# A change to a kernel

A Trainium2 kernel in raw Bass. Each change is traced through the code before it is run; then its result is given, and at the end why.

## The inputs

From the reference program:

~~~python
D_MODEL = 1024
BATCH = 1
SEQ = 256
DEPTH = 2
N_MIXERS = 2
N_CONV_LAYERS = (DEPTH + 1) // 2
N_ATTN_LAYERS = DEPTH // 2
N_HEADS = 16
HEAD_DIM = D_MODEL // N_HEADS
MOBA_BLOCK = 256
MOBA_TOP_K = 3
Q_CHUNK = 64
CONV_WIDTH = 31
D_FF = 4 * D_MODEL
N_MOD = 6
EPS = 1e-6
GRID_W = 64
CTX_LEN = 256
CHUNK = 128
A_WIDTH = 2 * D_MODEL
A_GROUPS = 8
A_GW = A_WIDTH // A_GROUPS
HEAD_DIM_2 = 64
N_HEADS_2 = D_MODEL // HEAD_DIM_2
N_KV_HEADS = N_HEADS_2 // 4
GQA_GROUP = N_HEADS_2 // N_KV_HEADS
B_WIDTH = N_HEADS_2 * HEAD_DIM_2
KV_WIDTH = N_KV_HEADS * HEAD_DIM_2
WINDOW = 128
ATT_BLOCK = 128
BAND = ATT_BLOCK + 2 * WINDOW
ROPE_AXIS_DIM = HEAD_DIM_2 // 2
ROPE_BASE = 10000.0
LN_EPS = 1e-5
NEG_INF = -1e30
_drawn_inputs = setup_inputs
def setup_inputs(seed=0):
    out = dict(first_inputs(seed))
    for name, value in second_inputs(seed + 1).items():
        if name != "x":
            out[name + "_2"] = value
    return out
def setup_inputs(seed=0):
    import zlib
    import numpy as np
    out = dict(_drawn_inputs(seed))
    spreads = {}
    factors = {'conv_b_in': 8.0,
     'conv_dw_b': 7.645,
     'conv_ln_b': 8.0,
     'conv_b_out': 8.0,
     'attn_q_norm_g': 8.0,
     'attn_k_norm_g': 6.382,
     'ctx_2': 8.0,
     'c_ctx_2': 4.108,
     'ada_b_2': 8.0,
     'ln_b_2': 4.027,
     'a_ln_g_2': 8.0,
     'a_ln_b_2': 8.0,
     'a_b_s_2': 8.0,
     'b_w_in_2': 2.703,
     'b_sink_2': 64.0,
     'b_w_out_2': 2.768}
    for name, (base, spread) in spreads.items():
        noise = np.random.default_rng([zlib.crc32(name.encode()), seed]).standard_normal(out[name].shape)
        drawn = base * np.exp(spread * noise) if base else spread * noise
        out[name] = __import__('jax').numpy.asarray(drawn.astype(out[name].dtype))
    for name, factor in factors.items():
        out[name] = (out[name] * factor).astype(out[name].dtype)
    return out
~~~

## The kernel

This version passes the check below. Parts that the changes do not touch are left out, as marked.

~~~python
import math
from contextlib import ExitStack
import numpy as np
import concourse.bass as bass
from concourse import mybir
P = 128
D = 1024
KT = D // P
T = 256
UC = 256
UNIT = KT * UC
RING = 4
SPLITS = 2
PAIRS = 3
# ... lines 15 to 36 left out
UNITS = []
# ... lines 38 to 41 left out
MLP0 = len(UNITS)
UNITS += mlp_units(0)
QKV = len(UNITS)
UNITS += [("q", j) for j in range(4)] + [("k", j) for j in range(4)] + [("v", j) for j in range(4)]
WO = len(UNITS)
UNITS += [("wo", j) for j in range(4)]
MLP1 = len(UNITS)
# ... lines 49 to 57 left out
MIX_B = len(UNITS)
UNITS += [("b_q", j) for j in range(4)] + [("b_z", 0), ("b_z", 1), ("b_k", 0)]
UNITS += [("b_z", 2), ("b_z", 3), ("b_v", 0)]
B_OUT = len(UNITS)
# ... lines 62 to 102 left out
LAST_CHUNK = {c[1]: n for n, c in enumerate(STREAM) if c[0] == "mod"}
SHIFT_AT = [WHERE[s] + RING for s in (2, 4, 6, 8)]
BLOCK_2 = VEC[2, 0, 0]
COND_2_AT = STREAM.index(("mod", BLOCK_2, 0))
# ... lines 107 to 110 left out
        return 8 if (layer, part) == (1, 1) else 2
    return 2 if part in (1, 4) or (layer == 0 and part == 2) else 1
MOD_DONE = [sum(mod_ops(i) for i in range(vi + 1)) for vi in range(len(VECTORS))]
# ... lines 114 to 127 stand in the diff
XU_WO = XU_MLP0 + 32
XU_MLP1 = XU_WO + 8
XU_A = XU_MLP1 + 32
XU_B = XU_A + 32
SET = [KT * i for i in range(12)]
FIRST_OF_SET = {0: 0, CONV_OUT: 1, MLP0: 2, QKV: 3, WO: 4, MLP1: 5, MIX_A: 7, MIX_B: 8, B_OUT: 10}
AHEAD = {MLP0 + 1: 1, QKV + 1: 0, MLP1 + 1: 1}
LAST = [MLP0 - 1, QKV - 1, MLP1 - 1]
KEEP_BUSY = {0: 6, CONV_OUT: 16, MLP0: 2, QKV: 2, MLP1: 2, MIX_B: 8}
BY_TOKEN = (2, 3, 4)
LAST_UPDATE = {}
for _first, _norm in ((CONV_OUT, 2), (QKV - 4, 3), (WO, 4), (MIX_B - 4, 5), (B_OUT, 7)):
# ... lines 140 to 165 left out
def f_index(w):
    return sum(1 for u in UNITS[:w] if u[0] == "w1")
def head_of(k, off):
    return 4 * (2 * (k // 4) + off) + k % 4
def build(nc, stream, cols_in, cond_in, const_in, x_in, ctx_in, ws_in, bs_in, out):
    with ExitStack() as ctx:
        def sb(name, shape, dt=F32):
            return ctx.enter_context(nc.sbuf_tensor(name, shape, dt))
        def sem(name):
            return ctx.enter_context(nc.semaphore(name))
        raw = sb("raw", [P, RING, UNIT])
        w_hi = sb("w_hi", [P, SPLITS, KT, UC], F32R)
# ... lines 178 to 187 stand in the diff
        dot = sb("dot", [P, 2, 2, KT])
        EV = sb("EV", [P, 2, 2 * T])
        WS = sb("WS", [P, 8, P])
        BS = sb("BS", [P, 8, P])
        SM = sb("SM", [P, 2, 2 * T])
        RR = sb("RR", [P, 2, P])
        col = sb("col", [P, NCOL])
        con = sb("con", [P, RESIDENT])
        half_b = sb("half_b", [P, 24])
        GX = sb("GX", [P, 1024])
        gqk = sb("gqk", [P, 1])
        neg_sink = sb("neg_sink", [P, HEADS])
        gain3 = sb("gain3", [P, 2, KT])
        shift3 = sb("shift3", [P, 2, KT])
        mod1 = sb("mod1", [P, 12, KT])
        mod2 = sb("mod2", [P, 6, 2, KT])
        gate_b = sb("gate_b", [P, KT])
        rows = sb("rows", [P, 3, T])
        bst = sb("bst", [P, 4, 8, 6])
        mv = sb("mv", [P, 4, 2])
        vr = sb("vr", [P, 4])
        token_rs = sb("token_rs", [P, 2])
# ... lines 210 to 215 stand in the diff
            return rows[:, 0, :], rows[:, 1, :], rows[:, 2, :], misc[:, 0, :]
        ident = con[:, CONST["ident"]:CONST["ident"] + P]
# ... lines 218 to 235 left out
        Q = V[:, 0:2048].rearrange("p (k t) -> p k t", k=KT)
        K1 = V[:, 2048:4096].rearrange("p (k t) -> p k t", k=KT)
# ... lines 238 to 245 left out
        ROPED = [(Q[:, 2 * j:2 * j + 2, :], Q_hi[:, 2 * j:2 * j + 2, :], Q_lo[:, 2 * j:2 * j + 2, :])
# ... lines 247 to 279 left out
        unit_done = sem("unit_done")
# ... lines 281 to 296 left out
        h_scaled = sem("h_scaled")
        h_final = sem("h_final")
# ... lines 299 to 305 stand in the diff
        u_shifted = [sem(f"u_shifted{b}") for b in range(2)]
        conv_summed = sem("conv_summed")
# ... lines 308 to 314 left out
        f_hi = sem("f_hi")
        f_sq = sem("f_sq")
        f_lo = sem("f_lo")
# ... lines 318 to 376 left out
        def tiles(w, n):
            return pair(w).rearrange("p (i t) -> p i t", i=2)[:, :, 0:n]
        A_OUT_2 = UNITS.index(("a_out", 1, 0))
        @block.sync
        def _(sp):
# ... lines 382 to 384 left out
            for n in range(NS):
# ... lines 386 to 388 left out
                if n in SHIFT_AT:
                    j = SHIFT_AT.index(n)
                    sp.wait_ge(drained["dve"], DRAINED[2 * j + 1][1])
# ... lines 392 to 398 left out
                if n == 1:
                    sp.dma_start(X[:, :, :], x_in).then_inc(x_loaded, 16)
# ... lines 401 to 424 left out
        def _(act):
            A = nc.scalar.activation
            def split_hi(w):
                n = WHERE[w]
                act.wait_ge(slot_loaded[n % RING], 16 * (n // RING + 1))
                if w >= SPLITS:
                    act.wait_ge(unit_done, w - 4 if w in AHEAD else w - SPLITS + 1)
                A(halves(w)[0].rearrange("p k c -> p (k c)"), raw[:, n % RING, :],
                  ACT.Copy).then_inc(weight_hi, 1)
            def squares(n, src, dst, ready, tiles_=range(KT)):
                for k in tiles_:
                    ready(k)
                    A(dst[:, k, :], src[:, k, :], ACT.Square).then_inc(sq_ready, 1)
# ... lines 438 to 445 left out
            def biased_hi(n, s, bias, src=H, c=0, first=None, which=range(KT)):
                first = 8 * n if first is None else first
                for k in which:
                    act.wait_ge(h_scaled, first + k + 1)
                    A(XH[:, k, c:c + T], src[:, k, :], ACT.Identity, bias=bias(k))\
                        .then_inc(acts_hi, 1)
            def modulated_hi(m, src, c, which):
                for k in which:
                    A(XH[:, k, c:c + T], src[:, k, :], ACT.Identity, bias=mod2[:, 0, m, k:k + 1],
                      scale=mod2[:, 1, m, k:k + 1]).then_inc(acts_hi, 1)
            def shift_copies(j):
                act.wait_ge(drained["dve"], DRAINED[2 * j + 1][1])
# ... lines 458 to 464 left out
            def conv_copy(j):
                act.wait_ge(conv_summed, j + 1)
# ... lines 467 to 478 stand in the diff
                e = EV[:, w % 2, :]
                if kind == "conv_g":
                    j = u[1]
                    for i in range(2):
                        if j >= 1:
                            act.wait_ge(drained["dve"], DRAINED[w - 2][1])
                        A(EV[:, j % 2, i * T:(i + 1) * T], tiles(w, T)[:, i, :], ACT.Tanh,
                          bias=half_b[:, 2 * j + i:2 * j + i + 1], scale=0.5).then_inc(gate_tanh, 1)
                elif kind == "conv_out":
                    j = u[1]
                    act.wait_ge(mod_step, MOD_DONE[2])
                    if j < 2:
                        act.wait_ge(drained["dve"], DRAINED[CONV_OUT - 1][1])
                    for i in range(2):
                        k = 2 * j + i
                        if j >= 2:
                            act.wait_ge(x_updated, XU_CONV + 2 * (j - 1))
                        if w in LAST and i == 1:
                            act.wait_ge(unit_done, w + 1)
                        ins = A(e[:, i * T:(i + 1) * T], tiles(w, T)[:, i, :], ACT.Identity,
                                bias=gate_b[:, k:k + 1], scale=mod1[:, 2, k:k + 1])
                        ins.then_inc(y_ready, 1)
                elif kind == "w1":
                    f = f_index(w)
# ... lines 503 to 518 stand in the diff
                      pair(w)[:, 0:2 * UC].rearrange("p (t c) -> p t c", t=2), ACT.Copy)\
                        .then_inc(drained["act"], 1)
                elif kind == "a_v":
                    j = u[1]
                    A(VA[:, :, UC * j:UC * (j + 1)], pair(w).rearrange("p (t c) -> p t c", t=4),
                      ACT.Gelu_apprx_tanh).then_inc(drained["act"], 1)
# ... lines 525 to 527 left out
                elif kind == "a_u":
# ... lines 529 to 531 left out
                    A(GU[j % 2], pair(w), ACT.Gelu_apprx_tanh).then_inc(drained["act"], 1)
                elif kind == "a_z":
# ... lines 534 to 538 left out
                    if j == 4:
                        act.wait_ge(unit_done, UNITS.index(("a_out", 0, 3)) + 1)
                    A(G_hi[:, 2 * (j % 4):2 * (j % 4) + 2, :], GU[j % 2].rearrange("p (i t) -> p i t", i=2),
                      ACT.Copy).then_inc(g_hi, 1)
                elif kind == "b_k":
                    A(K2[:, :, :], tiles(w, 2 * T), ACT.Copy).then_inc(drained["act"], 1)
                elif kind == "b_v":
                    A(V2[:, :, :], pair(w).rearrange("p (t c) -> p t c", t=4), ACT.Copy)\
                        .then_inc(drained["act"], 1)
                elif kind == "b_q":
                    j = u[1]
                    A(Q[:, 2 * j:2 * j + 2, :], tiles(w, T), ACT.Copy).then_inc(drained["act"], 1)
                elif kind == "b_z":
                    j = u[1]
                    if j >= 2:
                        act.wait_ge(drained["dve"], DRAINED[UNITS.index(("b_z", j - 2))][1])
# ... lines 555 to 559 left out
                if n in (2, 3, 4):
                    squares(n, X, H, lambda k: act.wait_ge(x_updated, LAST_XU[n] + k + 1),
# ... lines 562 to 571 left out
            def attention_1():
                for p in range(KT + 5):
# ... lines 574 to 588 left out
                    if p >= 4 and p < KT + 4:
                        k = p - 4
                        act.wait_ge(alibi_out, k + 1)
                        A(XH[:, k, 0:T], misc[:, k % 2, 0:T], ACT.Copy).then_inc(acts_hi, 1)
            def roped_tiles_hi(a, b):
                for n in range(a, b):
                    src, hi, _ = ROPED[n]
                    act.wait_ge(roped, 3 * (n + 1))
                    A(hi, src, ACT.Copy).then_inc(roped_hi, 1)
            def attention_2():
                roped_tiles_hi(4, 5)
                for p in range(HEADS + 5):
# ... lines 601 to 613 left out
                    if p >= 6 and p % 2 == 0:
                        k = (p - 6) // 2
                        act.wait_ge(o_gated, k + 1)
                        A(XH[:, k, 0:T], H[:, k, :], ACT.Copy).then_inc(acts_hi, 1)
            def boundary(n):
                if n in (MLP0, QKV, MLP1):
                    i, s, shift = {MLP0: (2, 2, 3), QKV: (3, 3, 6), MLP1: (4, 5, 9)}[n]
                    rstd(i)
                    act.wait_ge(unit_done, n)
# ... lines 623 to 625 left out
                elif n == CONV_OUT:
# ... lines 627 to 630 left out
                    for k in range(KT + 2):
# ... lines 632 to 635 left out
                        if k >= 2:
                            act.wait_ge(silu_step, 2 * (k - 2) + 2)
                            A(XH[:, k - 2, 0:T], TS[:, k - 2, :], ACT.Copy).then_inc(acts_hi, 1)
                elif n == WO:
                    attention_1()
                elif n == MIX_A:
                    act.wait_ge(row_sums, 1)
                    act.wait_ge(f_lo, 32)
# ... lines 644 to 646 left out
                    A(X[:, :, :], X[:, :, :], ACT.Copy, scale=ALPHA).then_inc(x_scaled, 1)
                elif n == MIX_B:
                    squares(5, X, H, lambda k: act.wait_ge(centred, 8 + k + 1))
# ... lines 650 to 656 left out
            A(half_b[:, 0:8], cl("conv_b_in", 8, 8), ACT.Copy, scale=0.5).then_inc(half_ready, 1)
            A(half_b[:, 8:16], cl("conv_ln_b", 0, 8), ACT.Copy, scale=0.5).then_inc(half_ready, 1)
            A(half_b[:, 16:24], cl("ln_b_2", 0, 8), ACT.Copy, scale=ALPHA).then_inc(half_ready, 1)
            act.wait_ge(half_ready, 3)
            act.wait_ge(x_loaded, 16)
            squares(0, X, H, lambda k: None)
            rstd(0)
            for s in range(NW + 2):
                if s - 1 == A_OUT_2 or s >= 2 and UNITS[s - 2][0] == "conv_g":
                    drain(s - 2)
# ... lines 667 to 670 left out
                if s + 2 in AHEAD:
                    split_hi(s + 2)
                if s + 1 in AHEAD:
# ... lines 674 to 680 stand in the diff
                if s in (5, 7):
                    conv_copy((s - 5) // 2)
                if s == COND_2_UNIT - 3:
                    act.wait_ge(cond_loaded, 32)
                    A(cond_t, cond_2, ACT.Tanh, scale=0.5).then_inc(cond_tanh, 1)
                if s == MIX_B + 2:
                    squares(6, C, H2, lambda k: act.wait_ge(centred, 16 + k + 1))
                if s == MIX_B + 3:
                    rstd(6)
                if s in (MIX_B + 7, MIX_B + 8):
                    for k in range(4 * (s - (MIX_B + 7)), 4 * (s - (MIX_B + 6))):
                        act.wait_ge(x_restored, k + 1)
                        A(X[:, k, :], X[:, k, :], ACT.Identity, bias=half_b[:, 16 + k:17 + k],
                          scale=ALPHA).then_inc(x_scaled, 1)
                if s in (MIX_B + 4, MIX_B + 5):
                    a = 4 * (s - (MIX_B + 4))
# ... lines 697 to 701 left out
                if s == CTX_AT + 4:
                    act.wait_ge(acts_lo, SET[7])
                    A(C[:, :, :], C[:, :, :], ACT.Copy, scale=ALPHA).then_inc(x_scaled, 1)
                    act.wait_ge(unit_done, UNITS.index(("w1", 1, 3, 3)) + 1)
                if 0 <= s - (CTX_AT + 4) < 4:
                    j = s - (CTX_AT + 4)
                    act.wait_ge(x_updated, XU_A - 8 + 2 * (j + 1))
# ... lines 709 to 711 left out
            squares(7, X, H, lambda k: act.wait_ge(centred, 24 + k + 1))
# ... lines 713 to 742 left out
        def _(dve):
            vec = nc.vector
            stt, ts, tt = vec.scalar_tensor_tensor, vec.tensor_scalar, vec.tensor_tensor
            count = {"x": 0, "mod": 0, "dots": 0}
            def split_lo(w):
                n = WHERE[w]
                hi, lo = halves(w)
# ... lines 750 to 752 left out
                if w in AHEAD:
                    assert WHERE[w] == WHERE[w - 1] + 1
                    ins.then_inc(ahead_split, 1)
                    dve.wait_ge(ahead_split, sorted(AHEAD).index(w) + 1)
                else:
                    ins.then_inc(unit_consumed, 2 if w + 1 in AHEAD else 1)
            def sigmoid_cond(part, t):
                dve.wait_ge(cond_tanh, part)
                ts(t, t, 0.5, 0.5, ALU.mult, ALU.add).then_inc(cond_ready, 1)
                dve.wait_ge(cond_ready, 2 * part - 1)
            def silu_cond(part, dst, c, t):
                tt(dst, t, c, ALU.mult).then_inc(cond_ready, 1)
# ... lines 765 to 826 left out
            def update_x(ins_of):
                if count["x"] >= 1:
                    dve.wait_ge(x_updated, max(1, count["x"] - 7))
                ins_of().then_inc(x_updated, 1)
                count["x"] += 1
            def centre(n, src):
# ... lines 833 to 837 left out
                for k in range(KT):
                    tt(src[:, k, :], src[:, k, :], mu, ALU.subtract).then_inc(centred, 1)
            def variance(n, eps):
# ... lines 841 to 846 left out
                ts(var, bank, 1.0 / D, eps, ALU.mult, ALU.add).then_inc(var_prep, 1)
# ... lines 848 to 858 left out
            def scale_and_split(n, s, src, dst, gain, bias, c=0, a=0, b=KT):
# ... lines 860 to 862 left out
                for k in range(a, b + 1):
                    if k < b:
                        scale_tile(n, k, src, dst, gain)
                    if k >= a + 1:
                        dve.wait_ge(acts_hi, SET[s] + k)
                        stt(out=XL[:, k - 1, c:c + T], in0=dst[:, k - 1, :], scalar=bias(k - 1),
                            in1=XH[:, k - 1, c:c + T].bitcast(F32), op0=ALU.add, op1=ALU.subtract)\
                            .then_inc(acts_lo, 1)
            def modulate_and_split(s, m, src, c, first, a):
                for k in range(a, a + 3):
                    if k < a + 2:
                        ts(H[:, k, :], src[:, k, :], mod2[:, 1, m, k:k + 1],
                           mod2[:, 0, m, k:k + 1], ALU.mult, ALU.add).then_inc(h_scaled, 1)
                    if k >= a + 1:
                        dve.wait_ge(h_scaled, first + k)
# ... lines 878 to 883 stand in the diff
                if kind == "conv_a":
                    return
                e = EV[:, w % 2, :]
                ei = e.rearrange("p (i t) -> p i t", i=2)
                if kind == "conv_g":
                    j = u[1]
                    g = EV[:, j % 2, :]
                    dve.wait_ge(gate_tanh, 2 * (j + 1))
                    ts(g, g, 0.5, 0.5, ALU.mult, ALU.add).then_inc(gate_half, 1)
                    dve.wait_ge(gate_half, j + 1)
                    for i in range(2):
                        k = 2 * j + i
                        ins = stt(out=U[:, k, PAD:PAD + T], in0=tiles(w - 1, T)[:, i, :],
                                  scalar=cl("conv_b_in", k), in1=g[:, i * T:(i + 1) * T],
                                  op0=ALU.add, op1=ALU.mult)
                    ins.then_inc(drained["dve"], 1)
                elif kind == "conv_out":
                    j = u[1]
                    for i in range(2):
                        k = 2 * j + i
                        dve.wait_ge(y_ready, k + 1)
                        update_x(lambda: tt(X[:, k, :], X[:, k, :], e[:, i * T:(i + 1) * T],
                                                  ALU.add))
                elif kind == "w1":
                    f = f_index(w)
# ... lines 909 to 911 left out
                    tt(fl, ei, fh.bitcast(F32), ALU.subtract).then_inc(f_lo, 1)
                elif kind in ("w2", "wo", "b_out"):
                    gate = {"w2": (1, u[1], 5), "wo": (1, 1, 2), "b_out": (2, 1, 2)}[kind]
                    dve.wait_ge(mod_step, MOD_DONE[VEC[gate]])
# ... lines 916 to 922 stand in the diff
                        if kind == "w2":
                            g = mod1[:, 6 * u[1] + 5, k:k + 1]
                        elif kind == "wo":
                            g = mod1[:, 8, k:k + 1]
# ... lines 927 to 940 stand in the diff
                    if j == 7:
                        norm_values()
                elif kind == "a_u":
                    if u[1]:
                        mix_values(u[1])
                elif kind == "a_z":
# ... lines 947 to 949 left out
                elif kind == "a_out":
                    half, j = u[1], u[2]
                    dve.wait_ge(mod_step, MOD_DONE[VEC[2, 0, 2]])
                    dve.wait_ge(unit_done, w + 1)
                    dve.wait_ge(x_scaled, 2)
                    for m, buf in enumerate((X, C)):
# ... lines 956 to 961 left out
                elif kind == "b_z":
                    j = u[1]
                    e = EV[:, j % 2, :]
                    ei = e.rearrange("p (i t) -> p i t", i=2)
                    dve.wait_ge(z_tanh, j + 1)
                    ts(e, e, 0.5, 0.5, ALU.mult, ALU.add).then_inc(z_half, 1)
                    dve.wait_ge(z_half, j + 1)
                    tt(SZ[:, 2 * j:2 * j + 2, :], tiles(w, T), ei, ALU.mult)\
                        .then_inc(drained["dve"], 1)
# ... lines 971 to 975 left out
            def rope(bank, dst, index):
                dve.wait_ge(tables_loaded, 32)
                dve.wait_ge(turned, index + 1)
# ... lines 979 to 983 left out
                tt(dst, dst, c2, ALU.mult).then_inc(roped, 1)
                dve.wait_ge(roped, 3 * index + 2)
                tt(dst, dst, r, ALU.add).then_inc(roped, 1)
                dve.wait_ge(roped, 3 * index + 3)
            def roped_tiles_lo(a, b):
                for n in range(a, b):
                    src, hi, lo = ROPED[n]
                    dve.wait_ge(roped_hi, n + 1)
                    tt(lo, src, hi.bitcast(F32), ALU.subtract).then_inc(roped_lo, 1)
            def qk_norm(w):
                if w == QKV + 4:
                    dve.wait_ge(q_sum, 1)
                    ts(rq, misc[0:HEADS, 0, 0:T], 1.0 / DH, EPS, ALU.mult, ALU.add).then_inc(q_prep, 1)
# ... lines 997 to 1001 left out
                if w in (QKV + 6, QKV + 7):
                    for b in range(2):
                        n = 2 * (w - (QKV + 6)) + b
                        dve.wait_ge(q_spread, n + 1)
                        dst = Q[:, 2 * n:2 * n + 2, :]
                        tt(dst, dst, misc[:, b, :].rearrange("p (i t) -> p i t", i=2), ALU.mult)\
                            .then_inc(q_final, 1)
                if w == QKV + 8:
                    dve.wait_ge(k_sum, 1)
                    ts(rk, misc[0:HEADS, 0, 0:T], 1.0 / DH, EPS, ALU.mult, ALU.add).then_inc(k_prep, 1)
                    dve.wait_ge(k_prep, 1)
                    vec.reciprocal(rk, rk).then_inc(k_prep, 1)
                if w in (QKV + 9, QKV + 10):
                    for b in range(2):
                        n = 2 * (w - (QKV + 9)) + b
                        dve.wait_ge(k_spread, n + 1)
                        dst = K1[:, 2 * n:2 * n + 2, :]
# ... lines 1019 to 1021 left out
            def norm_values():
# ... lines 1023 to 1026 left out
                ts(vr[:, :], mv[:, :, 1], LN_EPS, None, ALU.add).then_inc(v_prep, 1)
# ... lines 1028 to 1033 left out
            def mix_values(j):
                n = 7 * j
                for i in range(2):
                    stt(out=RR[:, i, :], in0=RSB[:, j, :], scalar=cl("a_ln_b", 2 * j + i),
                        in1=BS[:, j, :], op0=ALU.mult, op1=ALU.add).then_inc(g_dve, 1)
                dve.wait_ge(g_dve, n + 2)
                dve.wait_ge(mixed, j + 1)
                for i in range(2):
                    stt(out=SM[:, i, :].rearrange("p (c q) -> p c q", c=4),
                        in0=misc[:, i, :].rearrange("p (c q) -> p c q", c=4),
                        scalar=cl("a_ln_g", 2 * j + i),
                        in1=RR[:, i, :].unsqueeze(1).broadcast_to([P, 4, P]),
# ... lines 1046 to 1052 stand in the diff
                n = 7 * j
                g = GU[j % 2]
                dve.wait_ge(g_act, j + 1)
                ts(TZ, TZ, 0.5, 0.5, ALU.mult, ALU.add).then_inc(g_dve, 1)
                dve.wait_ge(g_dve, n + 6)
                tt(TZ, pair(w), TZ, ALU.mult).then_inc(drained["dve"], 1)
                dve.wait_ge(drained["dve"], DRAINED[w][1])
                tt(g, g, TZ, ALU.mult).then_inc(g_dve, 1)
# ... lines 1061 to 1063 left out
                tt(G_lo[:, k:k + 2, :], g.rearrange("p (i t) -> p i t", i=2),
# ... lines 1065 to 1094 left out
            def attention_2():
                dve.wait_ge(sink_negated, 1)
                for p in range(HEADS + 5):
# ... lines 1098 to 1117 left out
                    if p >= 5 and p % 2 == 1:
                        k = (p - 5) // 2
                        dve.wait_ge(pair_out, 2 * (k + 1))
                        tt(H[:, k, :], misc[:, k % 2, 0:T], SZ[:, k, :], ALU.mult).then_inc(o_gated, 1)
# ... lines 1122 to 1126 left out
            def boundary(n):
# ... lines 1128 to 1134 left out
                elif n == CONV_OUT:
# ... lines 1136 to 1138 left out
                    for k in range(KT + 3):
                        if k < KT:
                            scale_tile(1, k, CV, H, lambda k: cl("conv_ln_g", k))
                        if 1 <= k < KT + 1:
# ... lines 1143 to 1147 left out
                            stt(out=TS[:, i, :], in0=H[:, i, :], scalar=cl("conv_ln_b", i),
                                in1=TS[:, i, :], op0=ALU.add, op1=ALU.mult).then_inc(silu_step, 1)
# ... lines 1150 to 1168 left out
            tt(gqk[:, :], cl("qn_g"), cl("kn_g"), ALU.mult).then_inc(gqk_ready, 1)
            dve.wait_ge(gqk_ready, 1)
            at = 0
            for s in range(NW + 2):
                early = s - 1 == A_OUT_2 or s > 1 and (s - 1 in FIRST_OF_SET or UNITS[s - 2][0] == "conv_g")
                if early:
                    drain(s - 2)
# ... lines 1176 to 1183 left out
                    if s not in AHEAD:
                        split_lo(s)
                    at += 2 if s in BESIDE else 1
# ... lines 1187 to 1194 stand in the diff
                    build_blocks((s - 2) // 2)
                if s in BESIDE:
                    dots(BESIDE[s], (1,))
# ... lines 1198 to 1202 left out
                if s == MIX_B + 2:
                    centre(6, C)
                if s == MIX_B + 3:
                    variance(6, LN_EPS)
                if s in (MIX_B + 4, MIX_B + 5):
                    a = 4 * (s - (MIX_B + 4))
# ... lines 1209 to 1214 left out
                if s > 1 and s - 1 in FIRST_OF_SET:
                    dve.wait_ge(mod_step, max(1, count["mod"]))
                    dve.wait_ge(unit_done, s - 1)
# ... lines 1218 to 1222 left out
                if 0 <= s - (CTX_AT + 4) < 4:
                    j = s - (CTX_AT + 4)
                    dve.wait_ge(x_updated, XU_A - 8 + 2 * (j + 1))
                    dve.wait_ge(unit_done, UNITS.index(("w1", 1, 3, 3)) + 1)
# ... lines 1227 to 1233 left out
        def _(pe):
            mm = nc.tensor.matmul
# ... lines 1236 to 1245 left out
            def early_sums(n, j):
                which = (2 * j, 2 * j + 1)
                if n == 5:
                    for m, src in enumerate((X, C)):
                        sum_tiles(m, T, src,
                                  lambda k: pe.wait_ge(x_updated, XU_A + 16 + 4 * (j + 1)), which)
                elif n == 7:
                    pe.wait_ge(o_gated, KT)
                    sum_tiles(0, T, X, lambda k: pe.wait_ge(x_updated, XU_B + k + 1), which)
# ... lines 1255 to 1271 left out
            def conv(j):
# ... lines 1273 to 1276 left out
                for i in range(2):
                    for q in range(STEPS):
                        for g in range(SHIFTS):
                            ins = mm(conv_bank(j)[CHANS * g:CHANS * (g + 1), i, :],
                                     DG[j][:, SHIFTS * (STEPS * i + q) + g, :],
                                     U4[j % 2][:, i, g, SHIFTS * q:SHIFTS * q + T],
                                     start=(q == 0), stop=(q == STEPS - 1), skip_group_check=True)
                ins.then_inc(conv_summed, 1)
            def conv_sums(j):
                sum_tiles(0, T, CV, lambda k: pe.wait_ge(conv_copied, 2 * (j + 1)), (2 * j, 2 * j + 1))
            def three(out, lhs_hi, lhs_lo, rhs_hi, rhs_lo, start, stop):
# ... lines 1288 to 1293 stand in the diff
                pe.wait_ge(unit_consumed, WHERE[w] + 1 if w else WHERE[w] - 1)
                if w >= PAIRS:
                    who, n = DRAINED[w - PAIRS]
                    pe.wait_ge(drained[who], n)
                wh, wl = halves(w)
                s = FIRST_OF_SET.get(w)
                if kind == "b_k":
                    pe.wait_ge(acts_lo, SET[10])
                keep_busy(w, KEEP_BUSY.get(w, 0))
                if w in (MLP0, QKV, MLP1):
                    spread_rstd({MLP0: 2, QKV: 3, MLP1: 4}[w])
# ... lines 1305 to 1310 left out
                if kind in ("v", "a_v", "b_v"):
                    nt = 2 if kind == "v" else 4
                    order = [(t, k) for t in range(nt) for k in range(KT)]
                    if s is not None:
                        order = [(t, k) for a in range(2) for k in range(KT) for t in (a, a + 2)]
                    for t, k in order:
                        if t == 0:
                            ready(k)
                        ins = three(pair(w)[:, t * UC:(t + 1) * UC],
                                    XH[:, k, t * P:(t + 1) * P], XL[:, k, t * P:(t + 1) * P],
                                    wh[:, k, :], wl[:, k, :], k == 0, k == KT - 1)
                else:
# ... lines 1323 to 1334 stand in the diff
                    for i, k in order:
                        if i == 0:
# ... lines 1337 to 1345 stand in the diff
            def after(w):
# ... lines 1347 to 1353 stand in the diff
                                 H[:, k, :], start=(k == 0), stop=(k == KT - 1))
                    ins.then_inc(q_sum, 1)
                if w in (QKV + 6, QKV + 7):
                    pe.wait_ge(q_prep, 3)
                    for b in range(2):
                        n = 2 * (w - (QKV + 6)) + b
                        if n >= 2:
                            pe.wait_ge(q_final, n - 1)
                        for i in range(2):
                            k = 2 * n + i
                            ins = mm(misc[:, b, T * i:T * (i + 1)], spread[:, P * k:P * (k + 1)], rq,
# ... lines 1365 to 1371 stand in the diff
                                 C[:, k, :], start=(k == 0), stop=(k == KT - 1))
                    ins.then_inc(k_sum, 1)
                if w in (QKV + 9, QKV + 10):
                    pe.wait_ge(k_rstd, 1)
                    for b in range(2):
                        n = 2 * (w - (QKV + 9)) + b
                        if n >= 2:
                            pe.wait_ge(k_final, n - 1)
                        for i in range(2):
                            k = 2 * n + i
                            ins = mm(misc[:, b, T * i:T * (i + 1)], spread[:, P * k:P * (k + 1)], rk,
                                     start=True, stop=True)
                        ins.then_inc(k_spread, 1)
                if (kind == "a_u" and UNITS[w][1]) or UNITS[w] == ("a_z", 0):
# ... lines 1386 to 1389 left out
                    for i in range(2):
                        for t in range(4):
                            c = UC * j + P * i
                            ins = mm(misc[:, i, P * t:P * (t + 1)], VA[:, t, c:c + P], WS[:, j, :],
                                     start=True, stop=True)
                    ins.then_inc(mixed, 1)
# ... lines 1396 to 1408 stand in the diff
                pe.wait_ge(k_final, 4)
# ... lines 1410 to 1416 stand in the diff
                            for off in range(2):
                                r = 64 * off
                                ins = mm(prod[:, p % 2, 512 * off + a:512 * off + c],
                                         Q[r:r + DH, p, P * t:P * (t + 1)], K1[r:r + DH, p, 0:c - a],
# ... lines 1421 to 1433 left out
                    if 3 <= p < KT + 3:
# ... lines 1435 to 1438 left out
                        for c, (t, a) in enumerate(((0, 0), (1, 0), (1, P))):
                            for off in range(2):
                                r = 64 * off
                                v = V1[:, a // P, DH * (2 * h + off):DH * (2 * h + off + 1)]
                                ins = mm(misc[r:r + DH, h % 2, P * t:P * (t + 1)], v,
# ... lines 1444 to 1446 left out
            def attention_2():
                pe.wait_ge(drained["dve"], DRAINED[B_OUT - 2][1])
                for p in range(HEADS + 3):
# ... lines 1450 to 1456 stand in the diff
                            pe.wait_ge(roped_lo, 4 if p == 0 else 5)
                        for term in range(3):
                            for off in range(2):
# ... lines 1460 to 1462 left out
                                ins = mm(prod[:, p % 2, 512 * off:512 * (off + 1)], q, key,
# ... lines 1464 to 1543 left out
    A = 2 * D
# ... lines 1545 to 1658 left out
~~~

## The check

Each version is built for the chip and then run in the instruction-level simulator with its race detector on. The run must end, and the outputs must be finite and agree with the reference within bounds. A version can fail by a data race, a semaphore race, a deadlock, NaN or inf, wrong values, a read of memory that it has not written, or a refusal by the build. The simulator fills memory that was never written with NaN and refuses most reads of bytes that still belong to an earlier tile. The race detector takes semaphore waits and drains, with what follows from them, as order. Queue order serves between TensorE's matmuls and transposes, except in the row-tile case below; on another engine it does not order a compute instruction's write after an earlier compute instruction's read, whatever the distance. It also counts as data races, when nothing orders them, two engines on one PSUM bank and 32-partition quadrant, reads included; two matmuls from different row tiles of one tiling mode into one bank and quadrant; and two Pool instructions in which different Q7 cores both read or both write the same 16 partitions, the cores being counted from each operand's start partition. A wait on an engine's compute instruction covers its earlier compute instructions. Most reads of SBUF or PSUM bytes last written under another tensor's name are refused, padding included.

## Change 1, to the kernel above

~~~diff
--- before.py
+++ after.py
@@ -114,14 +114,21 @@
 BY_ACT = {"w1", "q", "k", "v", "a_v", "a_u", "b_k", "b_v", "b_q"}
 WITH_NEXT = {"conv_a"}
 UPDATES = {"conv_out": 2, "w2": 2, "wo": 2, "a_out": 4, "b_out": 2}
+JOINED = list(range(MLP0, MLP0 + 28)) + [QKV, QKV + 1, QKV + 2, QKV + 4, QKV + 5, QKV + 6] + list(range(MLP1, MLP1 + 6))
 DRAINED = []
-_n = {"act": 0, "dve": 0, "x": 0}
-for u in UNITS:
+ACT_DONE = {}
+X_DONE = {}
+_n = {"act": 0, "dve": 0, "x": 0, "sum": 0}
+for w, u in enumerate(UNITS):
     who = "act" if u[0] in BY_ACT else "x" if u[0] in UPDATES else "dve"
     if u[0] in WITH_NEXT:
         DRAINED.append((who, _n[who] + 1))
     else:
         _n[who] += UPDATES.get(u[0], 1)
+        ACT_DONE[w], X_DONE[w] = _n["act"], _n["x"]
+        if w in JOINED:
+            _n["sum"] += 1
+            who = "sum"
         DRAINED.append((who, _n[who]))
 XU_CONV = 0
 XU_MLP0 = XU_CONV + 8
@@ -178,10 +185,8 @@
         w_lo = sb("w_lo", [P, SPLITS, KT, UC], F32R)
         X = sb("X", [P, KT, T])
         C = sb("C", [P, KT, T])
-        XH = sb("XH", [P, KT, 2 * T], F32R)
-        XL = sb("XL", [P, KT, 2 * T], F32R)
-        FH = sb("FH", [P, 2 * KT * T], F32R)
-        FL = sb("FL", [P, 2 * KT * T], F32R)
+        X_both = sb("X_both", [P, 2, KT, 2 * T], F32R)
+        F_both = sb("F_both", [P, 2, 2 * KT * T], F32R)
         V = sb("V", [P, 8192])
         HT = sb("HT", [P, KT * T])
         cond = sb("cond", [P, 2, D])
@@ -210,6 +215,8 @@
         sm = sb("sm", [P, 3, 12])
         prod = ctx.enter_context(nc.psum_tensor("prod", [P, PAIRS, 1024], F32))
         misc = ctx.enter_context(nc.psum_tensor("misc", [P, 2, 512], F32))
+        XH, XL = X_both[:, 0], X_both[:, 1]
+        FH, FL = F_both[:, 0], F_both[:, 1]
         def stat_rows(n):
             if n == 6:
                 return GX[:, 0:T], GX[:, T:2 * T], GX[:, 2 * T:3 * T], misc[:, 1, :]
@@ -299,7 +306,9 @@
         acts_hi = sem("acts_hi")
         acts_lo = sem("acts_lo")
         x_updated = sem("x_updated")
-        drained = {"act": sem("drained_act"), "dve": sem("drained_dve"), "x": x_updated}
+        drained = {"act": sem("drained_act"), "dve": sem("drained_dve"), "x": x_updated,
+                   "sum": sem("blocks_summed")}
+        block_copied = sem("block_copied")
         x_scaled = sem("x_scaled")
         x_restored = sem("x_restored")
         diag_ready = sem("diag_ready")
@@ -467,12 +476,26 @@
                 for i in range(2):
                     A(CV[:, 2 * j + i, :], conv_bank(j)[:, i, :], ACT.Identity,
                       bias=cl("conv_dw_b", 2 * j + i)).then_inc(conv_copied, 1)
+            def copy_block(w):
+                u = UNITS[w]
+                j = u[-1]
+                dst = EV[:, w % 2, :].rearrange("p (i t) -> p i t", i=2)
+                if u[0] in ("q", "k"):
+                    dst = (Q if u[0] == "q" else K1)[:, 2 * j:2 * j + 2, :]
+                act.wait_ge(unit_done, w + 1)
+                if UNITS[w - 2][0] == "w1" and u[0] in ("w1", "w2"):
+                    act.wait_ge(f_lo, f_index(w - 2) + 1)
+                elif UNITS[w - 2][0] == "w2" and u[0] in ("w1", "w2"):
+                    act.wait_ge(x_updated, X_DONE[w - 2])
+                A(dst, tiles(w, 2 * T)[:, :, T:2 * T], ACT.Copy).then_inc(block_copied, 1)
             def drain(w):
                 u = UNITS[w]
                 kind = u[0]
                 if kind == "conv_a":
                     return
-                if w in LAST:
+                if w in JOINED:
+                    act.wait_ge(drained["sum"], DRAINED[w][1])
+                elif w in LAST:
                     act.wait_ge(half_done, LAST.index(w) + 1)
                 else:
                     act.wait_ge(unit_done, w + 1)
@@ -503,16 +526,20 @@
                     if f >= 2:
                         act.wait_ge(f_lo, f - 1)
                     ei = e.rearrange("p (i t) -> p i t", i=2)
-                    A(ei, tiles(w, T), ACT.Relu).then_inc(drained["act"], 1)
-                    act.wait_ge(drained["act"], DRAINED[w][1])
+                    if w not in JOINED and w - 2 in JOINED and UNITS[w - 2][0] == "w2":
+                        act.wait_ge(x_updated, X_DONE[w - 2])
+                    A(ei, ei if w in JOINED else tiles(w, T), ACT.Relu).then_inc(drained["act"], 1)
+                    act.wait_ge(drained["act"], ACT_DONE[w])
                     A(ei, ei, ACT.Square).then_inc(f_sq, 1)
                     act.wait_ge(f_sq, f + 1)
                     A(F_hi[:, u[2] % 2, 2 * u[3]:2 * u[3] + 2, :], ei, ACT.Copy).then_inc(f_hi, 1)
                 elif kind in ("q", "k"):
                     j = u[1]
                     dst, sq = (Q, H) if kind == "q" else (K1, C)
-                    A(dst[:, 2 * j:2 * j + 2, :], tiles(w, T), ACT.Copy)
-                    A(sq[:, 2 * j:2 * j + 2, :], tiles(w, T), ACT.Square).then_inc(drained["act"], 1)
+                    if w not in JOINED:
+                        A(dst[:, 2 * j:2 * j + 2, :], tiles(w, T), ACT.Copy)
+                    A(sq[:, 2 * j:2 * j + 2, :], dst[:, 2 * j:2 * j + 2, :] if w in JOINED else tiles(w, T),
+                      ACT.Square).then_inc(drained["act"], 1)
                 elif kind == "v":
                     j = u[1]
                     A(V1[:, :, UC * j:UC * (j + 1)],
@@ -674,7 +701,11 @@
                     nc.scalar.preload_act_table(ACT.Sqrt)
                 if s == 0:
                     boundary(0)
-                if s >= 2 and s - 1 != A_OUT_2 and UNITS[s - 2][0] != "conv_g":
+                if s - 2 in JOINED:
+                    copy_block(s - 2)
+                if s - 3 in JOINED and UNITS[s - 3][0] != "w2":
+                    drain(s - 3)
+                if s >= 2 and s - 2 not in JOINED and s - 1 != A_OUT_2 and UNITS[s - 2][0] != "conv_g":
                     drain(s - 2)
                 if s in (3, 5, 7):
                     shift_copies((s - 3) // 2)
@@ -878,6 +909,14 @@
                         dve.wait_ge(acts_hi, SET[s] + k)
                         tt(XL[:, k - 1, c:c + T], H[:, k - 1, :], XH[:, k - 1, c:c + T].bitcast(F32),
                            ALU.subtract).then_inc(acts_lo, 1)
+            def join(w):
+                u = UNITS[w]
+                j = u[-1]
+                dst = EV[:, w % 2, :].rearrange("p (i t) -> p i t", i=2)
+                if u[0] in ("q", "k"):
+                    dst = (Q if u[0] == "q" else K1)[:, 2 * j:2 * j + 2, :]
+                dve.wait_ge(block_copied, DRAINED[w][1])
+                tt(dst, tiles(w, T), dst, ALU.add).then_inc(drained["sum"], 1)
             def drain(w):
                 u = UNITS[w]
                 kind = u[0]
@@ -916,7 +955,9 @@
                     j = u[-1]
                     for i in range(2):
                         k = 2 * j + i
-                        if w in LAST and i == 0:
+                        if w in JOINED:
+                            dve.wait_ge(drained["sum"], DRAINED[w][1])
+                        elif w in LAST and i == 0:
                             dve.wait_ge(half_done, LAST.index(w) + 1)
                         else:
                             dve.wait_ge(unit_done, w + 1)
@@ -927,14 +968,15 @@
                         else:
                             g = mod2[:, 5, 0, k:k + 1]
                             dve.wait_ge(x_scaled, 2 + KT)
-                        update_x(lambda: stt(out=X[:, k, :], in0=tiles(w, T)[:, i, :],
+                        y = ei if w in JOINED else tiles(w, T)
+                        update_x(lambda: stt(out=X[:, k, :], in0=y[:, i, :],
                                                    scalar=g, in1=X[:, k, :], op0=ALU.mult,
                                                    op1=ALU.add))
                 elif kind in ("k", "v"):
                     qk_norm(w)
                 elif kind == "a_v":
                     j = u[1]
-                    dve.wait_ge(drained["act"], DRAINED[w][1])
+                    dve.wait_ge(drained["act"], ACT_DONE[w])
                     for t in range(4):
                         vec.bn_stats(bst[:, t, j, :], VA[:, t, UC * j:UC * (j + 1)])\
                             .then_inc(v_stats, 1)
@@ -1046,7 +1088,7 @@
                         op0=ALU.mult, op1=ALU.add).then_inc(g_dve, 1)
                 dve.wait_ge(g_dve, n + 4)
                 w = UNITS.index(("a_u", j))
-                dve.wait_ge(drained["act"], DRAINED[w][1])
+                dve.wait_ge(drained["act"], ACT_DONE[w])
                 g = GU[j % 2]
                 tt(g, g, SM[:, :, :].rearrange("p i t -> p (i t)"), ALU.mult).then_inc(g_dve, 1)
             def mix_gates(j, w):
@@ -1187,8 +1229,12 @@
                 if s == 0:
                     dve.wait_ge(mod_step, count["mod"])
                     boundary(0)
-                if s >= 2 and not early:
+                if s - 2 in JOINED:
+                    join(s - 2)
+                if s >= 2 and not early and (s - 2 not in JOINED or UNITS[s - 2][0] != "w1"):
                     drain(s - 2)
+                if s - 3 in JOINED and UNITS[s - 3][0] == "w1":
+                    drain(s - 3)
                 if s + 2 in AHEAD:
                     split_lo(s + 2)
                 if s in (2, 4, 6, 8):
@@ -1288,6 +1334,9 @@
                 mm(out, lhs_hi, rhs_hi, start=start, stop=False)
                 mm(out, lhs_hi, rhs_lo, start=False, stop=False)
                 return mm(out, lhs_lo, rhs_hi, start=False, stop=stop)
+            def joined(out, lhs_hi, lhs_lo, rhs, start, stop):
+                mm(out.rearrange("p (h t) -> p h t", h=2), lhs_hi, rhs, start=start, stop=stop)
+                return mm(out[:, 0:T], lhs_lo, rhs[:, 0, :], start=False, stop=stop, skip_group_check=True)
             def unit(w):
                 u = UNITS[w]
                 kind = u[0]
@@ -1323,12 +1372,14 @@
                     if kind == "w2":
                         pe.wait_ge(f_lo, 16 * u[1] + 4 * (u[2] + 1))
                         hi, lo, nt = F_hi[:, u[2] % 2], F_lo[:, u[2] % 2], T
+                        both = F_both[:, :, KT * T * (u[2] % 2):KT * T * (u[2] % 2 + 1)]\
+                            .rearrange("p h (k t) -> p h k t", k=KT)
                     elif kind == "a_out":
                         pe.wait_ge(g_lo, 4 * (u[1] + 1) - (u[2] == 0))
                         hi, lo, nt = G_hi, G_lo, 2 * T
                     else:
                         nt = 2 * T if kind in ("a_u", "a_z", "b_k") else T
-                        hi, lo = XH, XL
+                        hi, lo, both = XH, XL, X_both
                     order = [(i, k) for i in range(2) for k in range(KT)]
                     if s is not None or u[-1] == 0:
                         order = [(i, k) for k in range(KT) for i in range(2)]
@@ -1337,9 +1388,13 @@
                             ready(k)
                         if kind == "a_out" and u[2] == 0 and (i, k) == (0, 6):
                             pe.wait_ge(g_lo, 4 * (u[1] + 1))
-                        ins = three(tiles(w, nt)[:, i, :], wh[:, k, P * i:P * (i + 1)],
-                                    wl[:, k, P * i:P * (i + 1)], hi[:, k, 0:nt], lo[:, k, 0:nt],
-                                    k == 0, k == KT - 1)
+                        if w in JOINED:
+                            ins = joined(tiles(w, 2 * T)[:, i, :], wh[:, k, P * i:P * (i + 1)],
+                                         wl[:, k, P * i:P * (i + 1)], both[:, :, k, 0:T], k == 0, k == KT - 1)
+                        else:
+                            ins = three(tiles(w, nt)[:, i, :], wh[:, k, P * i:P * (i + 1)],
+                                        wl[:, k, P * i:P * (i + 1)], hi[:, k, 0:nt], lo[:, k, 0:nt],
+                                        k == 0, k == KT - 1)
                         if w in LAST and (i, k) == (0, KT - 1):
                             ins.then_inc(half_done, 1)
                 ins.then_inc(unit_done, 1)
@@ -1347,7 +1402,7 @@
                 kind = UNITS[w][0]
                 if w == QKV + 4:
                     pe.wait_ge(params_loaded, 112)
-                    pe.wait_ge(drained["act"], DRAINED[QKV + 3][1])
+                    pe.wait_ge(drained["act"], ACT_DONE[QKV + 3])
                     pe.wait_ge(acts_lo, SET[4])
                     for k in range(KT):
                         ins = mm(misc[0:HEADS, 0, 0:T], by_head[:, HEADS * k:HEADS * (k + 1)],
@@ -1365,7 +1420,7 @@
                                      start=True, stop=True)
                         ins.then_inc(q_spread, 1)
                 if w == QKV + 8:
-                    pe.wait_ge(drained["act"], DRAINED[QKV + 7][1])
+                    pe.wait_ge(drained["act"], ACT_DONE[QKV + 7])
                     pe.wait_ge(q_final, 4)
                     for k in range(KT):
                         ins = mm(misc[0:HEADS, 0, 0:T], by_head[:, HEADS * k:HEADS * (k + 1)],
@@ -1396,13 +1451,13 @@
                 if kind == "b_z":
                     j = UNITS[w][1]
                     if j == 0:
-                        pe.wait_ge(drained["act"], DRAINED[MIX_B + 3][1])
+                        pe.wait_ge(drained["act"], ACT_DONE[MIX_B + 3])
                     else:
                         pe.wait_ge(roped, 3 * (j - 1) + 1)
                     mm(misc[:, 0, :], perm, Q[:, 2 * j:2 * j + 2, :], start=True, stop=True)\
                         .then_inc(turned, 1)
                     if j == 2:
-                        pe.wait_ge(drained["act"], DRAINED[UNITS.index(("b_k", 0))][1])
+                        pe.wait_ge(drained["act"], ACT_DONE[UNITS.index(("b_k", 0))])
                         mm(misc[:, 1, :], perm, K2[:, :, 0:T], start=True, stop=True)\
                             .then_inc(turned, 1)
             def attention_1():
@@ -1410,7 +1465,7 @@
                 for p in range(KT + 4):
                     if p < KT:
                         if p < 2:
-                            pe.wait_ge(drained["act"], DRAINED[WO - 2 + p][1])
+                            pe.wait_ge(drained["act"], ACT_DONE[WO - 2 + p])
                         if p >= 2:
                             pe.wait_ge(alibi_max, 4 * (p - 2) + 4)
                         for t, (a, c) in enumerate(((0, P), (P, 3 * P))):
@@ -1450,7 +1505,7 @@
                     if p < HEADS:
                         k, t = p // 2, p % 2
                         if p == 1:
-                            pe.wait_ge(drained["act"], DRAINED[B_OUT - 1][1])
+                            pe.wait_ge(drained["act"], ACT_DONE[B_OUT - 1])
                         if p >= 2:
                             pe.wait_ge(pair_max, 2 * (p - 2) + 2)
                         if p in (0, 2 * (KT - 2)):
~~~

### Trace

1. The diff in order.
- Tables: `JOINED`, `ACT_DONE`, `X_DONE`; `DRAINED` of a joined unit now names the semaphore "sum".
- SBUF: `X_both` and `F_both` replace XH/XL and FH/FL at equal bytes, with the old names as views.
- Semaphores: `blocks_summed` and `block_copied`.
- ACT: `copy_block(w)` writes the second 256 columns of each bank into EV[w%2] or Q/K1. `drain` waits on "sum", and w1, q and k read SBUF.
- ACT loop: `copy_block(s-2)`, then a joined `drain(s-3)`, then an unjoined `drain(s-2)`.
- DVE: `join(w)` adds columns 0:T. w2 reads `ei`, and several waits move to `ACT_DONE`.
- DVE loop: `join(s-2)`, then `drain(s-2)` unless joined w1, then `drain(s-3)` for joined w1.
- PE: `joined` issues two matmuls instead of three, operand `both`, waits through `ACT_DONE`.

2. Views. `X_both` is 2·8·512 elements per partition, the sum of the old XH and XL. `F_both` is 2·4096, likewise. `both[:, :, k, 0:T]` is [128, 2, 256], partition in dim 0 and later dims inside the row, as the Trainium skill's SBUF page asks. For w2 the slice starts at 2048·(u[2]%2), matching `F_hi[:, u[2] % 2]`, provided the unprinted F_hi view is the plain half/k/t split. This closes on the printed shapes.

3. PSUM arithmetic. `tiles(w, 2*T)[:, i, :]` is 512 fp32, one 2 KiB bank. The first matmul writes hi·hi in columns 0:256 and hi·lo in 256:512, with start at k=0. The second adds lo·hi into 0:256 with start=False. The PSUM page says a matmul without `first_mm` adds where the bit is set; the first matmul set it. The two blocks sum to the old three products. In the k-outer order, i=0 and i=1 are different banks, so one start does not clear the other's bits. The second matmul after stop carries `skip_group_check=True`. The numbers are right.

4. Who reads the banks, and when may they be reused? ACT waits `unit_done, w + 1`, reads 256:512 and increments `block_copied`. DVE waits `block_copied, DRAINED[w][1]`, then reads 0:256 and increments "sum". PE's unit w+3 waits `drained[who], n` with who = "sum". ACT and DVE never share the bank at one time, and the new start comes after both. Closed by these waits.

5. Counts. ACT still increments `drained["act"]` once per joined w1, q or k, as `_n["act"]` does, so `ACT_DONE` stays exact. For q, steps QKV+3, +4 and +5 drain q0, q1 and q2. Step QKV+5 then also drains unjoined q3, after q2 in ACT's order. `ACT_DONE[QKV + 3]` therefore covers all four.

6. Entry to EV. `copy_block(MLP0)` has w-2 = conv_out and waits for no EV reader. Could DVE still be reading EV for `tt(X[:, k, :], X[:, k, :], e...)`? Unit MLP0's operands come from statistics over the updated X, through `squares(n, X, H, lambda k: act.wait_ge(x_updated, ...))`, so `unit_done` for MLP0 follows those reads. Closed.

7. Steady EV reuse. Joined w after w1: `act.wait_ge(f_lo, f_index(w - 2) + 1)`. After w2: `act.wait_ge(x_updated, X_DONE[w - 2])`. A middle joined w1 with f=5 is copied at step w+2, waiting f_lo ≥ 4. DVE drains f=3 at step w+1, and ACT copied it to F_hi one step earlier than this copy. Both progress and WAR order hold while f_lo rises in f order.

8. Order of units inside the MLP. `mlp_units` is left out. Two orders fit the double-buffered F: the pipelined one (w1 c0, w1 c1, w2 c0, w1 c2, ...) and the direct one (w1 c0, w2 c0, ...). The direct one is tested first. Unit MLP0+4 would be w2 chunk 0, waiting f_lo ≥ 4. DVE step MLP0+6 first runs `join(MLP0+4)`, and only afterwards `drain(MLP0+3)`, which gives the fourth f_lo. Unit MLP0+4 cannot run before it, so that order would deadlock. In the pipelined order w2 c0 is MLP0+8 and needs f_lo 4, given at step MLP0+6. It progresses, and the two F halves serve that overlap.

9. The pipelined order at the end of the last joined range. `JOINED` ends with MLP1+5. There MLP1+4, +5, +6 and +7 are w1 with f = 20, 21, 22, 23 (16 from layer 0). Does f_lo still rise in f order? DVE by step:
- s = MLP1+7: `join(MLP1+5)`, no drain(s-2) because it is a joined w1, then `drain(MLP1+4)`: f_lo = 21.
- s = MLP1+8: s-2 = MLP1+6 is not in JOINED, so `if s >= 2 and not early and (s - 2 not in JOINED or ...)` runs `drain(MLP1+6)` first, f=22: f_lo = 22. Then `if s - 3 in JOINED and UNITS[s - 3][0] == "w1"` runs `drain(MLP1+5)`, f=21: f_lo = 23.
No `early` condition holds here: MLP1+7 is not A_OUT_2 and no first of a set, and UNITS[MLP1+6] is no conv_g.
So DVE swaps f=21 and f=22. ACT does not: its loop has `drain(s - 3)` before `drain(s - 2)`.

10. Does the swap stall? DVE `drain(MLP1+6)` needs f_hi of f=22. ACT needs f_lo ≥ 21 for it (`act.wait_ge(f_lo, f - 1)`), which step MLP1+7 gave. No deadlock.

11. Who relies on f_lo = 22? ACT at step MLP1+9 drains f=23, unjoined: `act.wait_ge(f_lo, f - 1)` is f_lo ≥ 22, then `A(ei, ... tiles(w, T), ACT.Relu)` writes EV[(MLP1+7)%2]. The wait is meant to cover the reader of f=21, unit MLP1+5, which has the same parity and so the same EV half. But value 22 is now reached by the subtract of f=22, while `tt(fl, ei, fh.bitcast(F32), ALU.subtract)` of f=21 comes later on DVE and still reads that half.

12. Can another wait give the order? ACT also waits `unit_done, w + 1` for MLP1+7. That unit needs weights split by DVE at step MLP1+7 and "sum" of MLP1+4, both before DVE step MLP1+8. ACT's weight split for MLP1+9 waits unit_done MLP1+8, the same unit. The added x_updated wait applies only when w-2 is a joined w2. ACT's wait for sum of MLP1+5 covers the join, not the later subtract. None of these reaches the f=21 subtract, so ACT's write and DVE's read are unordered.

13. The other transitions. At MLP0+28 the neighbours are w2, drained at s-2 on DVE, so nothing swaps. For w1 followed by w2 in the joined range, drain(w2) runs before drain(w1), but they increment different semaphores, and each EV reuse names its own. At q3 and k3 no drain(s-3) exists on DVE for those kinds.

14. Weighing. The joined product, banks and counts hold. The pipelined order gives an unordered write and read of EV at MLP1+7 against MLP1+5, visible to the detector whatever the timing. The direct order would instead deadlock in the first MLP. The double-buffered F favours the pipelined order, so a data race on EV is the forecast, with deadlock second.

Verdict before the run: it fails with a data race (chance of passing: 7 in 100).

### Result

The version failed with a data race.

~~~text
RaceCondition: Single-core race (core 0)
WRITE(EV) without proper synchronization with prior op READ(EV) which is DVE instruction #647, but this WRITE is only synchronized with DVE instructions through #646.
Prior Instruction I-3285 : DVE TensorTensor wait:S[f_hi]>=22 out=[dt.float32r@F_both_set+6656:[[8192, 128], [1, 512]]] in=[dt.float32@EV_set+512:[[1024, 128], [1, 512]], dt.float32@F_both_set+2560:[[8192, 128], [1, 512]]] op=AluOpType.subtract  update:S[f_lo]++1
Current Instruction I-1450 : ACT Activation wait:S[f_lo]>=22 out=[dt.float32@EV_set+512:[[1024, 128], [1, 512]]] in=[dt.float32@prod_set+1024:[[3072, 128], [512, 2], [1, 256]], 0, 1, 0] func=ActivationFunctionType.Relu  update:S[drained_act]++1
~~~

## Trying a fix

Steps 9, 11 and 12 found this. The message's `f_hi` >= 22 subtract is f=21, unit MLP1+5, reading `EV_set+512`; its `f_lo` >= 22 `Relu` is f=23, unit MLP1+7. The repair can make DVE drain the older joined w1 first.

~~~diff
--- before.py
+++ after.py
@@ -1232,8 +1232,8 @@
                 if s - 2 in JOINED:
                     join(s - 2)
+                if s - 3 in JOINED and UNITS[s - 3][0] == "w1":
+                    drain(s - 3)
                 if s >= 2 and not early and (s - 2 not in JOINED or UNITS[s - 2][0] != "w1"):
                     drain(s - 2)
-                if s - 3 in JOINED and UNITS[s - 3][0] == "w1":
-                    drain(s - 3)
                 if s + 2 in AHEAD:
                     split_lo(s + 2)
~~~

At step MLP1+8 DVE now subtracts f=21, then f=22, so `f_lo` 22 covers the reader of the EV half. No count changes. Where w2 follows w1, w1 now drains first; ACT supplies its `f_hi` after a copy and a sum already issued, so no cycle appears. The joined attention waits precede the reported place and likely ran. What remains is a later hidden fault in the left-out lines. Chance of passing: 88 in 100.

The patched version passed the check.

The pass confirms that `f_lo` 22 now covers the `EV` reader; the patched version was not run on a chip. It cures the fault with no new semaphore or wait. Where a joined w2 follows w1, its update of `X` now queues behind the w1 drain; swapping only where unit s-2 is a w1 would also do.

## Why change 1 failed

A semaphore value orders only the DVE instructions up to the one that reaches it; the message shows this rule. Before the change DVE drained every w1 at s-2, in unit order, which protected ACT's wait on `f_lo`. A chip could be harmed too: the Trainium skill's architecture page calls unsynced concurrent access to the same memory a real hazard. Whether the timing would hit it was not run.

The trace in hindsight. The forecast was right, and by the true cause. Steps 9, 11 and 12 decided it, and they hold.

Step 8 rested on the left-out `mlp_units` and chose the pipelined order. The message supports it. Both orders number the f = 21 subtract alike, so its offset in `F_both` does not choose between them. The race does: in the direct order f = 21 would be MLP1+9, outside `JOINED` and drained in unit order, so `f_lo` could not reach 22 before that subtract. The deadlock kept as second choice in step 14 belongs to the direct order and does not arise, as the passing run also shows.

Step 2 assumed the unprinted `F_hi` view, and the printed offset agrees. Step 6 leaned on statistics code that is partly left out; the patched version passed with no report there.

To carry over. When a change delays some units' drains by one step and leaves others as they were, walk the step where the delayed range ends on each engine, and check that every shared counting semaphore still rises in the order that its waits assume.
